# A change to a kernel

A Trainium2 kernel in raw Bass. Each change is traced through the code before it is run; then its result is given, and at the end why.

## The inputs

From the reference program:

~~~python
D_MODEL = 1024
BATCH = 1
SEQ = 128
DEPTH = 2
DEC_BATCH = 1
DEC_SEQ = 256
PAST_LEN = 128
GRID_W = 64
N_EVEN = (DEPTH + 1) // 2
N_ODD = DEPTH // 2
EPS = 1e-6
GLA_HEADS = 4
GLA_DK = 64
GLA_DV = 128
GLA_LOWRANK = 16
GLA_GATE_TEMP = 16.0
GLA_CHUNK = 64
ATT_HEADS = 8
ATT_KV_HEADS = 2
ATT_GROUP = ATT_HEADS // ATT_KV_HEADS
ATT_HD = 64
WINDOW = 128
ATT_BLOCK = 128
ROPE_BASE = 10000.0
ROPE_AXIS_DIMS = ATT_HD // 2
NEG = -1e30
IN_WIDTHS = (GLA_HEADS * GLA_DK, GLA_HEADS * GLA_DK, GLA_HEADS * GLA_DV, GLA_HEADS * GLA_DV,
             ATT_HEADS * ATT_HD, ATT_KV_HEADS * ATT_HD, ATT_KV_HEADS * ATT_HD, 2 * GLA_LOWRANK)
IN_WIDTH = sum(IN_WIDTHS)
IN_SPLITS = tuple(int(v) for v in np.cumsum(IN_WIDTHS)[:-1])
MIX_WIDTH = GLA_HEADS * GLA_DV + ATT_HEADS * ATT_HD
RWKV_HEAD = 64
RWKV_HEADS = D_MODEL // RWKV_HEAD
W_LORA = 64
A_LORA = 64
G_LORA = 128
RWKV_LN_EPS = 64e-5
N_GROUPS = 4
EXP_PER_GROUP = 4
N_EXPERTS = N_GROUPS * EXP_PER_GROUP
TOP_K = 2
~~~

The reference program's inputs, by name, type and shape:

~~~text
x_prompt: float32 [1, 128, 1024]
x_sample: float32 [1, 256, 1024]
c: float32 [1, 1024]
cache_attn_k: float32 [1, 1, 128, 2, 64]
cache_attn_v: float32 [1, 1, 128, 2, 64]
state_gla: float32 [1, 1, 2, 4, 64, 128]
state_rwkv: float32 [1, 1, 2, 16, 64, 64]
c_ctx: float32 [1024]
ada_w: float32 [2, 1024, 6144]
ada_b: float32 [2, 6144]
norm_mix: float32 [2, 1024]
norm_ffn: float32 [2, 1024]
norm_out: float32 [1024]
ev_w_in: float32 [1, 1024, 2336]
ev_w_out: float32 [1, 1024, 1024]
gla_dec_w: float32 [1, 2, 16, 256]
gla_dec_b: float32 [1, 2, 256]
gla_norm: float32 [1, 128]
att_sink: float32 [1, 8]
rw_mu: float32 [1, 6, 1024]
rw_wr: float32 [1, 1024, 1024]
rw_wk: float32 [1, 1024, 1024]
rw_wv: float32 [1, 1024, 1024]
rw_wo: float32 [1, 1024, 1024]
rw_w0: float32 [1, 2, 1024]
rw_w1: float32 [1, 2, 1024, 64]
rw_w2: float32 [1, 2, 64, 1024]
rw_a0: float32 [1, 2, 1024]
rw_a1: float32 [1, 2, 1024, 64]
rw_a2: float32 [1, 2, 64, 1024]
rw_g1: float32 [1, 1024, 128]
rw_g2: float32 [1, 128, 1024]
rw_kk: float32 [1, 1024]
rw_ka: float32 [1, 1024]
rw_rk: float32 [1, 16, 64]
rw_lnx_w: float32 [1, 1024]
rw_lnx_b: float32 [1, 1024]
moe_w_grp: float32 [2, 1024, 4]
moe_b_grp: float32 [2, 4]
moe_w_exp: float32 [2, 1024, 16]
moe_b_exp: float32 [2, 16]
moe_w_gate: float32 [2, 16, 1024, 512]
moe_w_up: float32 [2, 16, 1024, 512]
moe_w_down: float32 [2, 16, 512, 1024]
~~~

## The kernel

This version passes the check below. Parts that the changes do not touch are left out, as marked.

~~~python
from contextlib import ExitStack
import numpy as np
import concourse.bass as bass
from concourse import mybir
F32 = mybir.dt.float32
I32 = mybir.dt.int32
ALU = mybir.AluOpType
ACT = mybir.ActivationFunctionType
AX = mybir.AxisListType.X
P = 128
D = 1024
KC = D // P
CTX, LAT = 128, 256
T = CTX + LAT
STREAMS = ((0, 0, CTX), (1, CTX, T))
TILE = 2048
RING = 6
MC = 6 * KC
HD = 64
CH = 64
NCH = T // CH
GH, GV = 4, 128
AH, AKV = 8, 2
LR = 16
# ... lines 25 to 40 left out
AT_GATE = AT_LORA + 1
AT_WO = AT_GATE + 1
AT_MOE1 = AT_WO + 4
# ... lines 44 to 53 left out
V_DECB = V_GNORM + 1
# ... lines 55 to 64 left out
C_KEEP = C_I64 + CH
# ... lines 66 to 71 left out
def constants():
# ... lines 73 to 86 left out
    for n, s in enumerate(LEVELS):
# ... lines 88 to 101 left out
    row = (t // 64).astype(np.float32)[None, :] * freqs[:, None]
    col = (t % 64).astype(np.float32)[None, :] * freqs[:, None]
    ang = np.concatenate([row, row, col, col], 0)
    put_at = slice(0, HD)
# ... lines 106 to 120 left out
class Order:
    def __init__(self, eng, sem, past=None):
        self.eng, self.sem, self.past, self.n, self.at = eng, sem, past, 0, 0
# ... lines 124 to 129 left out
    def wait(self):
        self.eng.wait_ge(self.sem, self.at + self.n)
        if self.past is not None:
            self.eng.sem_inc(self.past, 1)
    def enter(self, i, per):
        self.start, self.per = self.n, per
        self.at = i * per
    def leave(self, turns):
        assert self.n - self.start == self.per, self.n - self.start
        self.n = self.start + self.per * turns
        self.at = 0
def build(nc, xT, cst, rcst, vec, sinkr, ckT, cv, zgla, zrwkv, wrt, brt, dec2, wa2, wstream,
          yT, kT_out, vT_out, gla_out, rwkv_out):
    ctx = ExitStack()
    def sb(name, words):
        return ctx.enter_context(nc.sbuf_tensor(name, [P, words], F32))
    def sem(name):
        return ctx.enter_context(nc.semaphore(name))
    with ctx:
        ring = sb("ring", RING * TILE)
        XT_ = sb("XT", KC * T)
        HT_ = sb("HT", KC * T)
        C = sb("consts", C_N)
        V = sb("vecs", V_N)
# ... lines 154 to 157 left out
        ps = ctx.enter_context(nc.psum_tensor("ps", [P, 8 * 512], F32))
        XT = XT_[:, :].rearrange("p (k t) -> p k t", k=KC)
# ... lines 160 to 165 left out
        def bank(b, cols=T, at=0):
            return ps[:, b * 512 + at:b * 512 + at + cols]
        def area(at, words, **dims):
            v = A[:, at:at + words]
            if not dims:
                return v
            names = " ".join(dims)
            return v.rearrange(f"p ({names}) -> p {names}", **dims)
        w_in = [sem(f"weight_tile_in_slot{i}") for i in range(RING)]
# ... lines 175 to 178 left out
        def stream(sp, end):
            n = issued[0]
            while n < end:
                if n >= RING and n + RING <= end:
                    turns = (end - n) // RING
                    with sp.Fori(0, turns) as i:
                        for j in range(RING):
                            m = n + j
                            sp.wait_ge(w_used, i * RING + (m - RING + 1))
                            sp.dma_start(ring[:, m % RING * TILE:(m % RING + 1) * TILE],
                                         wstream[bass.ds(i * RING + m, 1)].rearrange("a p n -> (a p) n")
                                         ).then_inc(w_in[m % RING], 16)
                    n += turns * RING
                    continue
                if n >= RING:
                    sp.wait_ge(w_used, n - RING + 1)
                sp.dma_start(ring[:, n % RING * TILE:(n % RING + 1) * TILE], wstream[n]).then_inc(w_in[n % RING], 16)
                n += 1
            issued[0] = n
        def tile_in(pe, n, i=0):
            pe.wait_ge(w_in[n % RING], i * 16 + 16 * (n // RING + 1))
        def tile(n, **dims):
            names = " ".join(dims)
            return ring[:, n % RING * TILE:(n % RING + 1) * TILE].rearrange(f"p ({names}) -> p {names}", **dims)
        def linear(pe, at, chunks, rhs, ready, freed, rhs_wait=None, last_of=2, first=0):
# ... lines 204 to 225 left out
        with nc.Block() as block:
            @block.sync
            def _(sp):
                stream(sp, AT_IN + RING)
            @block.scalar
            def _(act):
# ... lines 232 to 239 left out
                with act.Fori(0, N_ADA // RING) as i:
                    for b in range(RING // 2):
                        act.wait_ge(w_used, i * RING + (2 * b + 2))
                        act.activation(ROWS[0:2, bass.ds(i * (RING * 256) + b * 512, 512)], bank(b, 512)[0:2],
                                       ACT.Copy).then_inc(s_ada_ev, 1)
            @block.tensor
            def _(pe):
                pe.wait_ge(s_cond, 1)
                with pe.Fori(0, N_ADA // RING) as i:
                    for j in range(RING):
                        if j % 2 == 0:
                            pe.wait_ge(s_ada_ev, i * (RING // 2) + (j // 2 + 1))
# ... lines 252 to 257 left out
                pe.wait_ge(s_ada_ev, N_ADA // 2 + RING // 2)
# ... lines 259 to 262 left out
            def _(dve):
                dve.wait_ge(s_small, 48)
                dve.sem_inc(s_ada_ev, RING // 2)
# ... lines 266 to 269 left out
                for l in range(2):
                    for w, vn in ((0, V_NMIX), (1, V_NFFN)):
                        nw = V[:, vn + l * KC:vn + (l + 1) * KC].unsqueeze(2).broadcast_to([P, KC, 2])
                        last = dve.scalar_tensor_tensor(out=gain[:, l, w], in0=mod[:, l, 3 * w + 1], scalar=1.0,
                                                        in1=nw, op0=ALU.add, op1=ALU.mult)
                        dve_o(last)
# ... lines 276 to 278 left out
        def norm_block(l, w, end, save=None):
# ... lines 280 to 282 left out
            with nc.Block() as block:
# ... lines 284 to 287 left out
                def _(act):
# ... lines 289 to 291 left out
                    for k in range(KC):
                        act.wait_ge(s_xn, n * KC + k + 1)
                        if l is None:
                            act_o(act.activation(HT[:, k, :], HT[:, k, :], ACT.Copy,
                                                 scale=V[:, V_NOUT + k:V_NOUT + k + 1]))
                            continue
                        for c, a, b in STREAMS:
                            act_o.inc(act.activation(HT[:, k, a:b], HT[:, k, a:b], ACT.Identity,
                                                     bias=mod[:, l, 3 * w, k, c:c + 1],
# ... lines 301 to 320 left out
        norm_block(0, 0, AT_IN + RING)
        a_ = [0]
        def take(words):
            a_[0] += words
            return a_[0] - words
        QG = area(take(2 * T), 2 * T, c=2, t=T)
        KG = area(take(2 * T), 2 * T, c=2, t=T)
        GVT = area(take(4 * T), 4 * T, h=4, t=T)
        SG = area(take(4 * T), 4 * T, h=4, t=T)
        at_aq = take(8 * T)
        AQK = area(at_aq, 8 * T, h=8, t=T)
        AK = area(take(2 * T), 2 * T, h=2, t=T)
        AVT = area(take(T), T)
        LRT = area(take(T), T)
# ... lines 335 to 343 left out
        with nc.Block() as block:
# ... lines 345 to 363 left out
            def _(act):
                for m in range(19):
                    act.wait_ge(s_in, m + 1)
                    o = bank(m % 8)
                    if m < 2:
                        last = act.activation(QG[:, m, :], o, ACT.Copy, scale=HD ** -0.5)
                    elif m < 4:
                        last = act.activation(KG[:, m - 2, :], o, ACT.Copy)
                    elif m < 8:
                        last = act.activation(GVT[:, m - 4, :], o, ACT.Copy)
                    elif m < 12:
                        last = act.activation(SG[:, m - 8, :], o, ACT.Silu)
                    elif m < 16:
                        h = 2 * (m - 12)
                        act.activation(AQK[0:HD, h, :], o[0:HD], ACT.Copy, scale=HD ** -0.5)
                        last = act.activation(AQK[0:HD, h + 1, :], o[HD:P], ACT.Copy, scale=HD ** -0.5)
                    elif m == 16:
                        act.activation(AK[0:HD, 0, :], o[0:HD], ACT.Copy)
                        last = act.activation(AK[0:HD, 1, :], o[HD:P], ACT.Copy)
                    elif m == 17:
                        last = act.activation(AVT, o, ACT.Copy)
                    else:
                        last = act.activation(LRT[0:2 * LR, :], o[0:2 * LR], ACT.Copy)
                    last.then_inc(s_in_ev, 1)
# ... lines 388 to 390 left out
        assert at_tmp + 10 * LAT + 8 * T <= 30880
        s_rows, s_ldp, s_rope, s_free = sem("value_rows_ready"), sem("decay_products_ready"), sem("rotated_ready"), sem("rope_banks_read")
        s_z, s_l = sem("decay_argument_ready"), sem("decay_log_ready")
        with nc.Block() as block:
            @block.scalar
            def _(act):
# ... lines 397 to 399 left out
                for r in range(2):
                    act.wait_ge(s_rows, r + 1)
                    act_o.inc(act.activation(GVR[:, r], ps[:, 1024 * r:1024 * r + NCH * GV].rearrange(
                        "p (n v) -> p n v", v=GV), ACT.Copy))
                act.wait_ge(s_rows, 3)
                act_o(act.activation(VR, bank(4).rearrange("p (a d) -> p a d", d=P), ACT.Copy))
                act.sem_inc(s_free, 1)
                for r in range(2):
                    for d in range(2):
# ... lines 409 to 411 left out
                        act_o.inc(act.activation(Z_[:, r, d, :], o, ACT.Identity,
                                                 bias=V[:, V_DECB + u:V_DECB + u + 1]))
# ... lines 414 to 421 left out
                act.activation(ef, ef, ACT.Ln, bias=1.0).then_inc(s_l, 1)
            @block.tensor
            def _(pe):
                for r in range(2):
                    for n in range(NCH):
                        for hp in range(2):
                            mm = pe.matmul(ps[HD * hp:HD * hp + HD, 1024 * r + GV * n:1024 * r + GV * (n + 1)],
# ... lines 429 to 476 left out
        with nc.Block() as block:
# ... lines 478 to 480 left out
            def _(pe):
# ... lines 482 to 500 left out
                def mix(u):
# ... lines 502 to 509 left out
                    for a, v in enumerate(vs):
# ... lines 511 to 521 left out
            def _(act):
                def exps(u):
# ... lines 524 to 528 left out
                    act.activation(ST[:, u, 3:4], SINK[:, h:h + 1], ACT.Exp, bias=ST[:, u, 1:2])
                    act.activation(PR[:, u % 2, 0:n], S[:, u % 3, 0:n], ACT.Exp, bias=ST[:, u, 1:2],
                                   accum_out=ST[:, u, 2:3]).then_inc(s_p, 1)
                def store_turned(u):
# ... lines 533 to 536 left out
                    act.activation(PTR[:, u % 2, 0:n], bank(3 + u % 2, n), ACT.Copy).then_inc(s_ptc, 1)
                def store_out(u):
# ... lines 539 to 541 left out
                    act.activation(OT[p0:p0 + HD, 4 + h // 2, t0:t0 + P], bank(5 + u % 2, P)[p0:p0 + HD],
                                   ACT.Copy).then_inc(s_aoc, 1)
# ... lines 544 to 582 left out
        assert a_[0] <= at_aq + 8 * T
# ... lines 584 to 592 left out
        assert a_[0] <= 30880
        LANES = ((0, (2, 3, 4, 5)), (1, (5, 4, 3, 2)), (0, (0, 1)), (1, (1, 0)))
        def lanes_at(s):
            return [(a, d, n[s]) for a, (d, n) in enumerate(LANES) if s < len(n)]
# ... lines 597 to 601 left out
        with nc.Block() as block:
# ... lines 603 to 610 left out
            def _(dve):
# ... lines 612 to 644 left out
                for r in range(2):
                    dve.wait_ge(s_am, r + 1)
                    m = C[:, C_INCL:C_INCL + 2 * CH].rearrange("p (d i) -> p d i", d=2).unsqueeze(2)
                    dve.tensor_tensor(AT[:, r], ps[:, 1024 * r:1024 * r + 2 * T].rearrange("p (d n i) -> p d n i", d=2, n=NCH),
                                      m.broadcast_to([P, 2, NCH, CH]), ALU.mult).then_inc(s_ams, 1)
                    dve.tensor_copy(KDR[:, r], ps[:, 2048 + 1024 * r:2048 + 1024 * r + 2 * T].rearrange(
# ... lines 651 to 662 left out
            def _(act):
# ... lines 664 to 670 left out
                for s in range(4):
                    act.wait_ge(s_go, s + 1)
                    for a, d, n in lanes_at(s):
                        src = ps[:, 0:1024].rearrange("p (x r a i) -> p r x a i", x=2, r=2, a=4)[:, :, :, a, :]
                        dst = OF[:, d].rearrange("p (r x) t -> p r x t", r=2)[:, :, :, CH * n:CH * n + CH]
                        act_o.inc(act.activation(dst, src, ACT.Copy))
# ... lines 677 to 684 left out
            def _(pe):
                pe.wait_ge(s_qk, 1)
                for r in range(2):
                    for which in range(2):
                        for d in range(2):
                            for n in range(NCH):
                                for hp in range(2):
                                    h = slice(HD * hp, HD * hp + HD)
                                    i = slice(CH * n, CH * n + CH)
                                    c = 1024 * r + 2048 * which + T * d + CH * n
                                    o = ps[h, c:c + CH]
# ... lines 696 to 702 left out
                for s in range(4):
# ... lines 704 to 706 left out
                    for r in range(2):
                        for hp in range(2):
                            h = slice(HD * hp, HD * hp + HD)
                            for a, d, n in lanes_at(s):
                                c = ((2 * hp + r) * 4 + a) * CH
                                o = ps[:, c:c + CH]
# ... lines 713 to 715 left out
                    for r in range(2):
                        for hp in range(2):
                            h = slice(HD * hp, HD * hp + HD)
# ... lines 719 to 726 left out
        with nc.Block() as block:
            @block.vector
            def _(dve):
# ... lines 730 to 733 left out
                dve.tensor_scalar(SQ4.rearrange("p (h t) -> p h t", h=4),
                                  ps[:, 0:2048].rearrange("p (h t) -> p h t", h=4)[:, :, 0:T],
# ... lines 736 to 754 left out
        def out_block(l, at, src, end, name):
            s_o, s_oc = sem(name + "_ready"), sem(name + "_added")
            with nc.Block() as block:
# ... lines 758 to 764 left out
                def _(dve):
                    for m in range(KC):
                        dve.wait_ge(s_o, m + 1)
                        for c, a, b in STREAMS:
                            last = dve.scalar_tensor_tensor(out=XT[:, m, a:b], in0=bank(m)[:, a:b],
                                                            scalar=mod[:, l, 2, m, c:c + 1], in1=XT[:, m, a:b],
                                                            op0=ALU.mult, op1=ALU.add)
                        last.then_inc(s_oc, 1)
        out_block(0, AT_OUT, OT, AT_OUT + N_OUT + RING, "mixer0_out")
        def moe_block(l, at, end):
# ... lines 775 to 794 left out
            with nc.Block() as block:
# ... lines 796 to 817 left out
                def _(act):
                    act.wait_ge(s_m, 1)
                    for a in range(3):
                        act_o.inc(act.activation(RW[:, a, 44:48], LG[:, a, 0:4], ACT.Exp, bias=RW[:, a, 40:41],
                                                 accum_out=RW[:, a, 48:49]))
                        act_o.inc(act.activation(RW[:, a, 49:50], RW[:, a, 38:39], ACT.Exp, bias=RW[:, a, 39:40]))
# ... lines 824 to 887 left out
            assert o1 + 12 * CAP + T + D <= 30880
# ... lines 889 to 895 left out
            with nc.Block() as block:
# ... lines 897 to 957 left out
                def gathered_act(act):
                    for a in range(3):
                        act.wait_ge(s_ga, a + 1)
                        act.activation(HR[:, a, :], ps[:, 1024 * a:1024 * a + 1024], ACT.Copy).then_inc(s_hr, 1)
                    def store_gathered(ready):
                        act.wait_ge(s_ga, ready)
                        act.activation(HG[:, 0:4], bank(3, 4 * CAP).rearrange("p (k s) -> p k s", k=4), ACT.Copy)
                        act.activation(HG[:, 4:8], bank(4, 4 * CAP).rearrange("p (k s) -> p k s", k=4),
                                       ACT.Copy).then_inc(s_hg, 1)
                    store_gathered(4)
                    with act.Fori(0, NE) as e:
# ... lines 969 to 973 left out
                        act.activation(SGT[0:CAP, :], bank(2)[0:CAP], ACT.Copy).then_inc(s_sgt, 1)
                        store_gathered(e + 5)
                        for j in range(2):
                            act.wait_ge(s_ou, e * 2 + (j + 1))
                            act.activation(OUTR[0:CAP, 512 * j:512 * j + 512], bank(6 + j, 512)[0:CAP],
                                           ACT.Copy).then_inc(s_ous, 1)
                def gathered_dve(dve):
# ... lines 981 to 996 left out
                    with dve.Fori(0, NE) as e:
                        order.enter(e, 6)
                        dve.wait_ge(s_ga, e + 4)
                        for a in range(3):
                            order.inc(dve.tensor_scalar(SEL[:, a, :], IOTA, RKM[:, a, bass.ds(e + 1, 1)], None, ALU.is_equal))
                            order.inc(dve.tensor_scalar(SELG[:, a, :], IOTA, RKM[:, a, bass.ds(e, 1)],
                                                        GATES[:, a, bass.ds(e, 1)], ALU.is_equal, ALU.mult))
# ... lines 1004 to 1053 left out
                def general_act(act):
                    act.wait_ge(s_tr, 1)
                    act.activation(GT[0:NE, :], bank(1)[0:NE], ACT.Copy).then_inc(s_sgt, 1)
                    for e in range(NE):
                        act.wait_ge(s_ga, e + 1)
                        act.activation(GB[:, e, :], bank(4 + e % 4), ACT.Copy).then_inc(s_hg, 1)
# ... lines 1060 to 1064 left out
                def general_dve(dve):
# ... lines 1066 to 1069 left out
                    with dve.Fori(0, NE) as e:
                        order.enter(e, 4)
                        for f in range(4):
                            dve.wait_ge(s_silu, e * 4 + (f + 1))
                            order(dve.tensor_tensor(SL[:, f % 2, :], SL[:, f % 2, :], bank(2 * (f % 2) + 1), ALU.mult))
                            dve.tensor_tensor(HID[:, f, :], SL[:, f % 2, :],
                                              GB[:, bass.ds(e, 1), :].rearrange("p a t -> p (a t)"),
# ... lines 1077 to 1104 left out
        norm_block(0, 1, AT_MOE0 + RING)
        moe_block(0, AT_MOE0, AT_RKV + RING)
        norm_block(1, 0, AT_RKV + RING)
        a_[0] = 0
        XX = area(take(KC * T), KC * T, k=KC, t=T)
        XM = [area(take(KC * T), KC * T, k=KC, t=T) for _ in range(2)]
        RT, KT, VT, GG = (area(take(KC * T), KC * T, k=KC, t=T) for _ in range(4))
        LH = area(take(2 * T), 2 * T, d=2, t=T)
        WA2 = area(take(2 * D), 2 * D, d=2, k=KC, c=P)
        GHID = area(take(T), T)
        at_top = a_[0]
        assert at_top <= 30880
        s_xx, s_xm, s_pj, s_pjc, s_wa = (sem("shift_ready"), sem("mixed_input_ready"), sem("rwkv_product_ready"),
                                         sem("rwkv_product_stored"), sem("second_factors_in"))
        with nc.Block() as block:
            MIX = (0, 2, 3, 1, 4, 5)
            @block.sync
            def _(sp):
                sp.dma_start(WA2, wa2).then_inc(s_wa, 16)
                stream(sp, AT_WO + 4)
                sp.wait_ge(s_wa, 16)
            @block.vector
            def _(dve):
# ... lines 1128 to 1135 left out
                for x, mu in enumerate(MIX):
                    if x >= 2:
                        dve.wait_ge(s_pj, done[x])
                    for k in range(KC):
                        last = dve.scalar_tensor_tensor(out=XM[x % 2][:, k, :], in0=XX[:, k, :],
                                                        scalar=V[:, V_MU + KC * mu + k:V_MU + KC * mu + k + 1],
                                                        in1=HT[:, k, :], op0=ALU.mult, op1=ALU.add)
                        dve_o.inc(last)
# ... lines 1144 to 1146 left out
            def _(pe):
# ... lines 1148 to 1162 left out
                pe.sem_inc(w_used, 1)
                tile_in(pe, AT_GATE)
                pe.wait_ge(s_xm, 6)
                g1 = ring[:, AT_GATE % RING * TILE:AT_GATE % RING * TILE + D].rearrange("p (k c) -> p k c", k=KC)
                g2 = ring[:, AT_GATE % RING * TILE + D:AT_GATE % RING * TILE + 2 * D]
                pe.wait_ge(s_pjc, 21)
                for k in range(KC):
                    mm = pe.matmul(bank(4), g1[:, k, :], XM[1][:, k, :], start=k == 0, stop=k == KC - 1)
                mm.then_inc(s_pj, 1)
                pe.wait_ge(s_pjc, 29)
                for m in range(KC):
                    pe.matmul(bank(m), g2[:, P * m:P * m + P], GHID, start=True, stop=True).then_inc(s_pj, 1)
                pe.wait_ge(s_pj, 37)
                pe.sem_inc(w_used, 1)
            @block.scalar
            def _(act):
                for m in range(37):
                    act.wait_ge(s_pj, m + 1)
                    if m < 24:
                        last = act.activation((RT, KT, VT)[m // 8][:, m % 8, :], bank(m % 8), ACT.Copy)
                    elif m < 26:
                        last = act.activation(LH[0:HD, m - 24, :], bank(m - 24)[0:HD], ACT.Tanh)
                    elif m < 28:
                        last = act.activation(LH[HD:P, m - 26, :], bank(m - 24)[HD:P], ACT.Copy)
                    elif m == 28:
                        last = act.activation(GHID, bank(4), ACT.Sigmoid)
                    else:
                        last = act.activation(GG[:, m - 29, :], bank(m - 29), ACT.Copy)
                    last.then_inc(s_pjc, 1)
        U2 = 2 * T
        low = 3 * KC * T
        a_[0] = 0
        LDF, BF, ALF, RHOF, BEF, KAF, BCF, KCF, KKAF, KDF, ATF, BTF = (area(take(U2), U2) for _ in range(12))
        assert a_[0] <= low
        a_[0] = at_top
        M1F, M2F, BCRF, KCRF = (area(take(U2), U2) for _ in range(4))
        VRW = area(take(T), T, n=NCH, v=HD)
# ... lines 1200 to 1218 stand in the diff
            return v.rearrange("p (d n i) -> p d n i", d=2, n=NCH)
# ... lines 1220 to 1230 stand in the diff
                "operands_kept", "inverse_level_ready", "level_left_ready", "level_left_stored", "level_right_ready",
                "rhs_ready", "rhs_stored", "solved_ready", "solved_stored", "step_products_ready", "step_out_stored",
                "state_updated", "out_sum_ready", "out_mean_ready", "out_squares_ready", "out_square_sums_ready",
                "out_variance_ready", "out_root_ready", "pair_done", "pair_state_out"))
        s_past = sem("rw_products_past_a_wait")
        pool_o = Order(nc.gpsimd, s_pool, sem("rw_pool_past_a_wait"))
        POOL_PER, DVE_PER = 22, 26
        NMA, NMS, NINV, NLL = 6, 5, 2 * (NLEV + 1), 2 * NLEV
        def two_banks(b):
            return ps[:, 512 * b:512 * b + 1024].rearrange("p (d w) -> p d w", d=2)[:, :, 0:T]
        def by_chunk(v):
            return v.rearrange("p d (n i) -> p d n i", i=CH)
        def msk(at):
            return C[:, at:at + 2 * CH].rearrange("p (d i) -> p d i", d=2).unsqueeze(2).broadcast_to([P, 2, NCH, CH])
        def msk1(at, d):
            return C[:, at + d * CH:at + d * CH + CH].unsqueeze(1).broadcast_to([P, NCH, CH])
        def each_pair(eng, core, prep):
            prep(eng, 0)
            with eng.Fori(0, KC - 1) as c:
                core(eng, c, prep)
            core(eng, KC - 1, None)
        with nc.Block() as block:
            @block.sync
            def _(sp):
                sp.sem_inc(s_po, 16)
                with sp.Fori(0, KC) as c:
                    sp.wait_ge(s_pd, c + 1)
                    sp.dma_start(ZW[:, 0:2], zrwkv[bass.ds(c, 1)].rearrange("r p d v -> (r p) d v")).then_inc(s_si, 16)
# ... lines 1259 to 1274 stand in the diff
                act.wait_ge(s_cu, j + 1)
                act.activation(EW, TW, ACT.Exp)
                act.activation(ALF, ALF, ACT.Exp)
                act.activation(RHOF, BF, ACT.Exp)
                act.activation(BEF, BF, ACT.Exp, scale=-1.0)
                act.activation(BCF, BCF, ACT.Exp).then_inc(s_ex2, 1)
            def prep_pool(pool, j):
                r_, k_ = RKV[:, 0, :], RKV[:, 1, :]
                b, ld = dt(BF), dt(LDF)
                kb, kkb, rb = (v.unsqueeze(1).broadcast_to([P, 2, T]) for v in (k_, KK, r_))
                pool.wait_ge(s_ic, j + 1)
                pool.sem_inc(pool_o.past, 1)
                pool_o(pool.tensor_scalar(KK, k_, PV[:, 4:5], None, ALU.mult))
                pool_o(pool.tensor_tensor(KK2, KK, KK, ALU.mult))
                pool.sem_inc(s_ksq, 1)
                pool.wait_ge(s_sg, j + 1)
                pool.sem_inc(pool_o.past, 1)
                pool_o(pool.tensor_scalar(LDF, LDF, -HALF_DECAY, None, ALU.mult))
                pool.sem_inc(s_ldr, 1)
                pool.wait_ge(s_cum, j + 1)
                pool.sem_inc(pool_o.past, 1)
                pool_o(pool.tensor_copy(TW, dn(BF)[:, :, :, CH - 1]))
                pool_o(pool.tensor_tensor(b[:, 1], ld[:, 1], b[:, 1], ALU.subtract))
                pool_o(pool.tensor_tensor(dn(BF)[:, 1], dn(BF)[:, 1],
                                          TW[:, 1].unsqueeze(2).broadcast_to([P, NCH, CH]), ALU.add))
                pool.wait_ge(s_cc, j + 1)
                pool_o.inc(pool.tensor_tensor(ALF, BF, LDF, ALU.subtract))
                pool_o.inc(pool.tensor_tensor(BCF.rearrange("p (n i) -> p n i", i=CH),
                                              TW.rearrange("p d n -> p (d n)").unsqueeze(2).broadcast_to([P, 2 * NCH, CH]),
                                              BF.rearrange("p (n i) -> p n i", i=CH), ALU.subtract))
                pool_o.wait()
                pool.sem_inc(s_cu, 1)
                pool.wait_ge(s_krr, j + 1)
                pool_o(pool.tensor_tensor(KK, KK, KK2, ALU.mult))
                pool_o(pool.tensor_scalar(KDF, KKAF, -1.0, PV[:, 5:6], ALU.add, ALU.mult))
                pool_o(pool.tensor_scalar(KDF, KDF, 1.0, None, ALU.add))
                pool_o.inc(pool.tensor_tensor(dt(KDF), dt(KDF), kb, ALU.mult))
                pool_o.inc(pool.tensor_tensor(dt(KKAF), dt(KKAF), kkb, ALU.mult))
                pool_o.wait()
                pool.wait_ge(s_ex2, j + 1)
                pool_o.inc(pool.tensor_tensor(dt(ALF), dt(ALF), kkb, ALU.mult))
                pool_o.inc(pool.tensor_tensor(dt(RHOF), dt(RHOF), rb, ALU.mult))
                pool_o.inc(pool.tensor_tensor(KAF, KDF, BEF, ALU.mult))
                pool_o.inc(pool.tensor_tensor(KCF, KDF, BCF, ALU.mult))
                pool_o.wait()
                pool_o.inc(pool.tensor_tensor(BEF, KKAF, BEF, ALU.mult))
                pool_o.inc(pool.tensor_tensor(BCF, KKAF, BCF, ALU.mult))
                pool_o(pool.tensor_tensor(KK, dt(KDF)[:, 0], dt(KDF)[:, 1], ALU.add))
                pool_o(pool.tensor_scalar(KK, KK, 0.5, PV[:, 6:7], ALU.mult, ALU.mult))
                pool_o(pool.tensor_tensor(KK, KK, r_, ALU.mult))
                pool.sem_inc(s_op, 1)
            def prep_dve(dve, j):
                dve.wait_ge(s_ldr, j + 1)
                for d in range(2):
                    last = dve.tensor_tensor_scan(dt(BF)[:, d], C[:, C_KEEP:C_KEEP + T], dt(LDF)[:, d], 0.0,
                                                  ALU.mult, ALU.add)
                last.then_inc(s_cum, 1)
            def prep_dve_root(dve, j):
                dve.wait_ge(s_kr, j + 1)
                dve.reciprocal(KK2, KK2).then_inc(s_krr, 1)
# ... lines 1335 to 1352 stand in the diff
                act.wait_ge(s_pd, c + 1)
                for x, (dst, b, n) in enumerate(((VRW.rearrange("p n v -> p (n v)"), 0, NCH), (BCRF, 5, 2 * NCH),
                                                 (KCRF, 2, 2 * NCH))):
                    act.wait_ge(s_rt, c * 3 + (x + 1))
                    for g, h in enumerate(halves):
                        last = act.activation(dst[h].rearrange("p (n k) -> p n k", k=HD),
                                              ps[0:HD, 512 * b:512 * b + n * P].rearrange("p (n g k) -> p n g k", n=n, g=2)
                                              [:, :, g, :], ACT.Copy)
                    last.then_inc(s_rst, 1)
                act.activation(EWC, EW, ACT.Copy)
                act.activation(LNV, PV[:, 7:9], ACT.Copy)
                act.activation(ALCF, ALF, ACT.Copy)
                act.activation(RHOCF, RHOF, ACT.Copy).then_inc(s_cc, 1)
                if prep:
                    act.wait_ge(s_bon, c + 1)
                    act.wait_ge(s_cc, c + 2)
                    prep(act, c + 1)
                act.wait_ge(s_vs, c + 2)
                act.activation(OD[:, 1], OD[:, 1], ACT.Sqrt).then_inc(s_or, 1)
            def core_dve(dve, c, prep):
                v_ = RKV[:, 2, :]
                dve.wait_ge(s_po, c * 16 + 16)
                dve_o.inc(dve.memset(ZW[:, 2:4], 0.0))
                i64 = C[:, C_I64:C_I64 + CH].unsqueeze(1).broadcast_to([P, NCH, CH])
                for d in range(2):
                    dve.wait_ge(s_ma, c * NMA + (d + 1))
                    a_t = by_chunk(two_banks(0))[:, d]
                    dve.tensor_tensor(dn(ATF)[:, d], a_t, msk1(C_STRICT, d), ALU.mult)
                    dve_o.inc(dve.tensor_tensor(dn(DTF)[:, d], a_t, msk1(C_LEV1T, d), ALU.mult))
                    dve_o.wait()
                    dve.sem_inc(s_ms, 1)
                    dve_o(dve.tensor_tensor(dn(DTF)[:, d], i64, dn(DTF)[:, d], ALU.subtract))
                    dve.transpose(dt(DF)[:, d], dt(DTF)[:, d]).then_inc(s_inv, 1)
                for n, (v, bk, cm) in enumerate(((BTF, 2, C_STRICT), (None, 6, None), (M1F, 4, C_INCL), (M2F, 2, C_INCL))):
                    dve.wait_ge(s_ma, c * NMA + (3 + n))
                    if v is None:
                        dve.tensor_tensor(BON, bank(bk), v_, ALU.mult).then_inc(s_bon, 1)
                    else:
                        dve.tensor_tensor(dn(v), by_chunk(two_banks(bk)), msk(cm), ALU.mult).then_inc(s_ms, 1)
                for n in range(1, NLEV + 1):
                    for d in range(2):
                        dve.wait_ge(s_ll, c * NLL + (2 * n - 1 + d))
                        dve.tensor_tensor(dn(PF)[:, d], by_chunk(two_banks(0))[:, d], msk1(C_LEV + 2 * n * CH, d),
                                          ALU.mult).then_inc(s_ls, 1)
                    for d in range(2):
                        dve.wait_ge(s_lr, c * NLL + (2 * n - 1 + d))
                        last = dve.tensor_tensor(dt(DTF)[:, d], dt(DTF)[:, d], two_banks(2)[:, d], ALU.subtract)
                        if n < NLEV:
                            dve_o(last)
                            last = dve.transpose(dt(DF)[:, d], dt(DTF)[:, d])
                        last.then_inc(s_inv, 1)
# ... lines 1404 to 1407 left out
                for s in range(4):
# ... lines 1409 to 1413 left out
                    dve.tensor_scalar(UU.rearrange("p a v -> p (a v)")[:, 0:w], bank(1, w), -1.0, None,
                                      ALU.mult).then_inc(s_sos, 1)
                    dve.wait_ge(s_st, c * 4 + (s + 1))
                    for a, d, n in ln:
                        last = dve.scalar_tensor_tensor(out=ZW[:, a], in0=ZW[:, a], scalar=EWC[:, d, n:n + 1],
                                                        in1=bank(3, HD, HD * a), op0=ALU.mult, op1=ALU.add)
                    dve_o(last)
                    dve.sem_inc(s_zu, 1)
                    for a, d, n in ln:
                        last = dve.tensor_copy(OD[:, d, CH * n:CH * n + CH], bank(2, CH, CH * a))
                    dve_o(last)
# ... lines 1425 to 1437 left out
                dve.tensor_tensor(OT[:, bass.ds(c, 1), :].rearrange("p a t -> p (a t)"), OD[:, 0],
                                  GG[:, bass.ds(c, 1), :].rearrange("p a t -> p (a t)"), ALU.mult).then_inc(s_pd, 1)
            def core_pe(pe, c, prep):
                chunks = [(d, n) for d in range(2) for n in range(NCH)]
                al, rho, be, ka, alc, rhoc = (dt(v) for v in (ALF, RHOF, BEF, KAF, ALCF, RHOCF))
                by_d = (chunks[:NCH], chunks[NCH:])
                def keep_clock(bk, count=1):
                    for _ in range(count):
                        pe.matmul(bank(bk, 2 * P), ident, C[:, 0:2 * P], start=True, stop=True)
                def each(bk, left, right, some=chunks, warm=None):
                    if warm:
                        keep_clock(*warm)
                    for d, n in some:
                        for h in halves:
                            mm = pe.matmul(bank(bk + d, CH, CH * n)[h], left(h, d, n), right(h, d, n), start=True, stop=True)
                    return mm
                def seg(v):
                    return lambda h, d, n: v[h, d, CH * n:CH * n + CH]
                def mat(v):
                    return lambda h, d, n: dn(v)[h, d, n]
                def turned(v, count, bk):
                    for n in range(count):
                        mm = pe.transpose(ps[0:HD, 512 * bk + P * n:512 * bk + P * n + P], v[:, CH * n:CH * n + CH], ident)
                    mm.then_inc(s_rt, 1)
                wait(pe, s_op, c + 1)
                for d in range(2):
                    each(0, seg(be), seg(al), by_d[d], warm=(7, 1)).then_inc(s_ma, 1)
                each(2, seg(ka), seg(al), warm=(7, 2)).then_inc(s_ma, 1)
                pe.matmul(bank(6), heads, KK, start=True, stop=True).then_inc(s_ma, 1)
                wait(pe, s_vs, c + 1)
                each(4, seg(be), seg(rho), warm=(7, 2)).then_inc(s_ma, 1)
                wait(pe, s_ms, c * NMS + 3)
                turned(RKV[:, 2, :], NCH, 0)
                each(2, seg(ka), seg(rho), warm=(7, 2)).then_inc(s_ma, 1)
                wait(pe, s_bon, c + 1)
                wait(pe, s_ms, c * NMS + 4)
                turned(BCF, 2 * NCH, 5)
                wait(pe, s_ms, c * NMS + 5)
                turned(KCF, 2 * NCH, 2)
                for n in range(1, NLEV + 1):
                    for d in range(2):
# ... lines 1479 to 1492 stand in the diff
                wait(pe, s_si, c * 16 + 16)
                wait(pe, s_cc, c + 2)
                bt, dT, m1, m2, bcr, kcr = (dn(v) for v in (BTF, DTF, M1F, M2F, BCRF, KCRF))
                for s in range(4):
                    ln = lanes_at(s)
                    if s:
                        wait(pe, s_zu, c * 4 + s)
                    for h in halves:
                        for a, d, n in ln:
                            o = bank(0, HD, HD * a)[h]
# ... lines 1503 to 1515 stand in the diff
                    for h in halves:
                        for a, d, n in ln:
                            z = bank(3, HD, HD * a)[h]
                            pe.matmul(z, bcr[h, d, n], UU[h, a], start=True, stop=False)
                            pe.matmul(z, kcr[h, d, n], VRW[h, n], start=False, stop=True)
                            o = bank(2, CH, CH * a)[h]
                            pe.matmul(o, ZW[h, a], rhoc[h, d, CH * n:CH * n + CH], start=True, stop=False)
# ... lines 1523 to 1529 stand in the diff
                pe.matmul(bank(4), heads, OD[:, 0], start=True, stop=True).then_inc(s_mean, 1)
                wait(pe, s_osq, c + 1)
                pe.matmul(bank(5), heads, OD[:, 1], start=True, stop=True).then_inc(s_var2, 1)
            @block.scalar
            def _(act):
# ... lines 1535 to 1540 stand in the diff
                    prep_pool(pool, c + 1)
                    pool_o.leave(KC - 1)
            @block.vector
            def _(dve):
                dve.sem_inc(s_pd, 1)
                dve.sem_inc(s_vs, 1)
                dve.sem_inc(s_cc, 1)
                prep_dve(dve, 0)
                prep_dve_root(dve, 0)
                with dve.Fori(0, KC - 1) as c:
                    dve_o.enter(c, DVE_PER)
                    core_dve(dve, c, prep_dve)
                    dve_o.leave(KC - 1)
                core_dve(dve, KC - 1, None)
            @block.tensor
            def _(pe):
                each_pair(pe, core_pe, prep_pe)
        out_block(1, AT_WO, OT, AT_MOE1 + RING, "mixer1_out")
        norm_block(1, 1, AT_MOE1 + RING)
        moe_block(1, AT_MOE1, N_TILES)
        norm_block(None, 0, N_TILES)
_INS = ["xT", "cst", "rcst", "vec", "sinkr", "ckT", "cv", "zgla", "zrwkv", "wrt", "brt", "dec2", "wa2", "wstream"]
_OUTS = [("yT", (P, KC * T)), ("kT_out", (HD, 2, CTX)), ("vT_out", (P, CTX)), ("gla_out", (2, P, 2, GV)),
         ("rwkv_out", (KC, P, 2, HD))]
def cols(v):
    return np.asarray(v, np.float32).reshape(-1, P).T
def tiles_of(w, width=256):
    k, n = w.shape
    return w.reshape(k // P, P, n // width, width).transpose(2, 1, 0, 3).reshape(n // width, P, -1)
def lay_out(i):
    f = {k: np.asarray(v) for k, v in i.items()}
    h = {}
    x = np.concatenate([f["x_prompt"][0], f["x_sample"][0]], 0)
    h["xT"] = np.ascontiguousarray(x.T.reshape(KC, P, T).transpose(1, 0, 2).reshape(P, KC * T))
    h["cst"] = constants()
    h["rcst"] = router_constants()
    v = np.zeros((P, V_N), np.float32)
    v[:, V_COND:V_COND + 2 * KC] = np.stack([cols(f["c_ctx"]), cols(f["c"][0])], 2).reshape(P, -1)
# ... lines 1579 to 1604 left out
    w = np.zeros((N_TILES, P, TILE), np.float32)
# ... lines 1606 to 1611 left out
    for l, at in ((0, AT_MOE0), (1, AT_MOE1)):
# ... lines 1613 to 1617 left out
    for n, name in enumerate(("rw_wr", "rw_wk", "rw_wv")):
        w[AT_RKV + 4 * n:AT_RKV + 4 * n + 4] = tiles_of(f[name][0])
    lora = np.concatenate([f["rw_w1"][0, 0], f["rw_w1"][0, 1], f["rw_a1"][0, 0], f["rw_a1"][0, 1]], 1)
    w[AT_LORA] = tiles_of(lora)[0]
    w[AT_GATE, :, :D] = tiles_of(f["rw_g1"][0], P)[0]
    w[AT_GATE, :, D:] = f["rw_g2"][0]
    w[AT_WO:AT_MOE1] = tiles_of(f["rw_wo"][0])
# ... lines 1625 to 1642 left out
~~~

## The check

Each version is built for the chip and then run in the instruction-level simulator with its race detector on. The run must end, and the outputs must be finite and agree with the reference within bounds. A version can fail by a data race, a semaphore race, a deadlock, NaN or inf, wrong values, a read of memory that it has not written, or a refusal by the build. The simulator fills memory that was never written with NaN and refuses most reads of bytes that still belong to an earlier tile. The race detector takes semaphore waits and drains, with what follows from them, as order. Queue order serves between TensorE's matmuls and transposes, except in the row-tile case below; on another engine it does not order a compute instruction's write after an earlier compute instruction's read, whatever the distance. It also counts as data races, when nothing orders them, two engines on one PSUM bank and 32-partition quadrant, reads included; two matmuls from different row tiles of one tiling mode into one bank and quadrant; and two Pool instructions in which different Q7 cores both read or both write the same 16 partitions, the cores being counted from each operand's start partition. A wait on an engine's compute instruction covers its earlier compute instructions. Most reads of SBUF or PSUM bytes last written under another tensor's name are refused, padding included.

## Change 1, to the kernel above

~~~diff
--- before.py
+++ after.py
@@ -1200,19 +1200,19 @@
         RKV = area(take(3 * T), 3 * T, x=3, t=T)
         PV = area(take(PAIR_VECS), PAIR_VECS)
         LNV = area(take(2), 2)
-        W2C = area(take(2 * P), 2 * P, d=2, c=P)
+        W2C = area(take(4 * P), 4 * P, g=2, d=2, c=P)
         KK = area(take(T), T)
         TW = area(take(2 * NCH), 2 * NCH, d=2, n=NCH)
         EW = area(take(2 * NCH), 2 * NCH, d=2, n=NCH)
         EWC = area(take(2 * NCH), 2 * NCH, d=2, n=NCH)
         ZW = area(take(4 * HD), 4 * HD, a=4, v=HD)
         RH = area(take(4 * HD), 4 * HD, a=4, v=HD)
-        UU = area(take(4 * HD), 4 * HD, a=4, v=HD)
         BON = GHID
         assert a_[0] <= 30880, a_[0]
         spare = (AT_WO + 4) % RING
-        assert (RING - spare) * TILE >= 5 * U2 and AT_WO % RING >= spare + 2
+        assert 2 * TILE >= 5 * U2 + 4 * HD and AT_WO % RING == spare + 2
         DF, DTF, PF, ALCF, RHOCF = (ring[:, spare * TILE + x * U2:spare * TILE + (x + 1) * U2] for x in range(5))
+        UU = ring[:, spare * TILE + 5 * U2:spare * TILE + 5 * U2 + 4 * HD].rearrange("p (a v) -> p a v", a=4)
         def dt(v):
             return v.rearrange("p (d t) -> p d t", d=2)
         def dn(v):
@@ -1220,11 +1220,11 @@
         OD = dt(PF)
         KK2 = KDF[:, 0:T]
         NLEV = len(LEVELS) - 1
-        (s_ic, s_si, s_lo, s_sg, s_ldr, s_cum, s_ksq, s_kss, s_kr, s_krr, s_cu, s_ex2, s_op, s_ma, s_ms, s_bon, s_rt, s_rst, s_cc, s_inv,
+        (s_w0, s_ic, s_si, s_lo, s_sg, s_ldr, s_cum, s_ksq, s_kss, s_kr, s_krr, s_cu, s_ex2, s_op, s_ma, s_ms, s_bon, s_rt, s_rst, s_cc, s_inv,
          s_ll, s_ls, s_lr, s_rh, s_rhs, s_so, s_sos, s_st, s_os, s_zu, s_osum, s_mean, s_osq, s_var2, s_vs, s_or, s_pd,
          s_po) = (
             sem("rw_" + name) for name in (
-                "pair_inputs_copied", "pair_state_in", "lora_products_ready", "lora_sigmoids_ready",
+                "factor_zeros_set", "pair_inputs_copied", "pair_state_in", "lora_products_ready", "lora_sigmoids_ready",
                 "log_decay_scaled", "log_decay_summed", "kk_squares_ready",
                 "kk_square_sums_ready", "kk_root_ready", "kk_scale_ready", "cumulated_ready", "decay_exps_ready",
                 "operands_ready", "matrices_ready", "matrices_stored", "bonus_stored", "rows_ready", "rows_stored",
@@ -1259,16 +1259,20 @@
                     sp.wait_ge(s_zu, c * 4 + 2)
                     sp.dma_start(rwkv_out[bass.ds(c, 1)].rearrange("r p d v -> (r p) d v"), ZW[:, 2:4]).then_inc(s_po, 16)
                 sp.wait_ge(s_po, 16 * KC + 16)
+            halves = (slice(0, HD), slice(HD, P))
+            def lora(x):
+                return ps[:, 2048 + x * T:2048 + x * T + T]
             def prep_act(act, j):
                 for x, src in enumerate((RT, KT, VT)):
                     act.activation(RKV[:, x, :], src[:, bass.ds(j, 1), :].rearrange("p a t -> p (a t)"), ACT.Copy)
-                act.activation(W2C, WA2[:, :, bass.ds(j, 1), :].rearrange("p d a c -> p d (a c)"), ACT.Copy)
+                for g, h in enumerate(halves):
+                    act.activation(W2C[h, g], WA2[h, :, bass.ds(j, 1), :].rearrange("p d a c -> p d (a c)"), ACT.Copy)
                 act.activation(PV, V[:, bass.ds(j * PAIR_VECS + V_PAIR, PAIR_VECS)], ACT.Copy).then_inc(s_ic, 1)
                 act.wait_ge(s_ic, j + 1)
                 act.wait_ge(s_lo, j + 1)
                 for d in range(2):
-                    act.activation(dt(LDF)[:, d], bank(4 + d), ACT.Sigmoid, bias=PV[:, d:d + 1])
-                    last = act.activation(dt(KKAF)[:, d], bank(6 + d), ACT.Sigmoid, bias=PV[:, 2 + d:3 + d])
+                    act.activation(dt(LDF)[:, d], lora(d), ACT.Sigmoid, bias=PV[:, d:d + 1])
+                    last = act.activation(dt(KKAF)[:, d], lora(2 + d), ACT.Sigmoid, bias=PV[:, 2 + d:3 + d])
                 last.then_inc(s_sg, 1)
                 act.wait_ge(s_kss, j + 1)
                 act.activation(KK2, bank(4), ACT.Sqrt, bias=C[:, C_TINY:C_TINY + 1]).then_inc(s_kr, 1)
@@ -1335,18 +1339,23 @@
             def wait(pe, s, value):
                 pe.wait_ge(s, value)
                 pe.sem_inc(s_past, 1)
-            halves = (slice(0, HD), slice(HD, P))
             def prep_pe_lora(pe, j):
                 wait(pe, s_ic, j + 1)
-                for d in range(2):
-                    for g in range(2):
-                        mm = pe.matmul(bank(4 + 2 * g + d), W2C[halves[g], d], LH[halves[g], d], start=True, stop=True)
+                for g in range(2):
+                    for d in range(2):
+                        a = (2 * g + d) * T
+                        cut = min(T, 512 - a % 512)
+                        for b, e in ((0, cut), (cut, T)):
+                            if b < e:
+                                mm = pe.matmul(ps[:, 2048 + a + b:2048 + a + e], W2C[:, g, d], LH[:, d, b:e],
+                                               start=True, stop=True)
                 mm.then_inc(s_lo, 1)
             def prep_pe_norm(pe, j):
                 wait(pe, s_ksq, j + 1)
                 wait(pe, s_sg, j + 1)
                 pe.matmul(bank(4), heads, KK2, start=True, stop=True).then_inc(s_kss, 1)
             def prep_pe(pe, j):
+                pe.wait_ge(s_w0, 1)
                 prep_pe_lora(pe, j)
                 prep_pe_norm(pe, j)
             def core_act(act, c, prep):
@@ -1479,14 +1488,17 @@
                         wait(pe, s_inv, c * NINV + (2 * n - 1 + d))
                         if n == 1 and d == 0:
                             wait(pe, s_rst, c * 3 + 1)
-                        each(0, mat(ATF), mat(DF), by_d[d], warm=(5, 1 if n > 2 else 0)).then_inc(s_ll, 1)
+                        each(0, mat(ATF), mat(DF), by_d[d], warm=(7, 1) if n > 1 else None).then_inc(s_ll, 1)
                     if n == 1:
+                        wait(pe, s_rst, c * 3 + 2)
+                        keep_clock(7, 3)
                         wait(pe, s_rst, c * 3 + 3)
                     if prep and n == 2:
+                        keep_clock(7, 3)
                         prep_pe_norm(pe, c + 1)
                     for d in range(2):
                         wait(pe, s_ls, c * NLL + (2 * n - 1 + d))
-                        each(2, mat(PF), mat(DTF), by_d[d], warm=(5, 1)).then_inc(s_lr, 1)
+                        each(2, mat(PF), mat(DTF), by_d[d], warm=(7, 1)).then_inc(s_lr, 1)
                     if prep and n == 1:
                         prep_pe_lora(pe, c + 1)
                 wait(pe, s_inv, c * NINV + NINV)
@@ -1503,13 +1515,13 @@
                             pe.matmul(o, alc[h, d, CH * n:CH * n + CH], ZW[h, a], start=True, stop=False)
                             mm = pe.matmul(o, bt[h, d, n], VRW[h, n], start=False, stop=True)
                     mm.then_inc(s_rh, 1)
-                    keep_clock(6, 2)
+                    keep_clock(7, 2)
                     wait(pe, s_rhs, c * 4 + (s + 1))
                     for h in halves:
                         for a, d, n in ln:
                             mm = pe.matmul(bank(1, HD, HD * a)[h], dT[h, d, n], RH[h, a], start=True, stop=True)
                     mm.then_inc(s_so, 1)
-                    keep_clock(6, 2)
+                    keep_clock(7, 2)
                     wait(pe, s_sos, c * 4 + (s + 1))
                     if s:
                         wait(pe, s_os, c * 4 + s)
@@ -1523,7 +1535,7 @@
                             pe.matmul(o, UU[h, a], m1[h, d, n], start=False, stop=False)
                             mm = pe.matmul(o, VRW[h, n], m2[h, d, n], start=False, stop=True)
                     mm.then_inc(s_st, 1)
-                    keep_clock(6, 2)
+                    keep_clock(7, 2)
                 wait(pe, s_osum, c + 1)
                 if prep:
                     wait(pe, s_kr, c + 2)
@@ -1535,6 +1547,10 @@
                 each_pair(act, core_act, prep_act)
             @block.gpsimd
             def _(pool):
+                for g in range(2):
+                    last = pool.memset(W2C[halves[1 - g], g], 0.0)
+                pool_o(last)
+                pool.sem_inc(s_w0, 1)
                 prep_pool(pool, 0)
                 with pool.Fori(0, KC - 1) as c:
                     pool_o.enter(c, POOL_PER)
~~~

### Trace

1. Inventory, in diff order.
   - Areas: `W2C` grows from 256 to 512 words (g, d, c). `UU` leaves area A for `ring` at `spare * TILE + 5 * U2`. The ring assert changes.
   - Semaphores: `s_w0` / "factor_zeros_set" is put first in both lists.
   - Act: `halves` moves up and `lora(x)` is added. `prep_act` fills `W2C[h, g]` per half, and the sigmoids read `lora(...)`.
   - PE prep: `prep_pe_lora` becomes full-row matmuls cut at bank edges. `prep_pe` waits `s_w0`.
   - PE core: warm-up matmuls move from banks 5 and 6 to bank 7. A wait `s_rst >= c*3+2` and two `keep_clock(7, 3)` are added.
   - Pool: two memsets, a `pool_o(last)` and an increment of `s_w0`.

2. Space. `W2C` adds 256 words and `UU` gives back 4·64 = 256, so A's total is unchanged and `assert a_[0] <= 30880` holds as before. In the ring, U2 = 768, 5·768 + 256 = 4096 and 2·2048 = 4096, so the first new assert holds exactly. For the second, spare is (AT_WO+4) mod 6, so AT_WO mod 6 is (spare+2) mod 6. The old test `>= spare + 2` passed, which needs no wrap, so equality holds.

3. Does `UU` share bytes with a live weight tile? It takes words 3840..4095 from slot `spare`, the end of slot spare+1. The WO tiles sit in spare+2..spare+5. The two lower slots held the LORA and GATE tiles, consumed in the earlier block. `stream(sp, AT_WO + 4)` stopped before the tiles that would refill them, and this block's printed sync code issues no `stream`. RHOCF ends at 3840, just where `UU` starts. DVE writes `UU` before `s_sos` and PE reads it after `wait(pe, s_sos, ...)`, under the name ring. These bytes are private to the block.

4. `W2C` contents. `act.activation(W2C[h, g], WA2[h, ...])` writes partitions 0..63 of g=0 and 64..127 of g=1, shape [64, 2, 128] on both sides. `pool.memset(W2C[halves[1 - g], g], 0.0)` writes 64..127 of g=0 and 0..63 of g=1. Together they cover all 512 words on 128 partitions with no overlap, so Act and Pool need no order between them. PE reads after `s_w0 >= 1` and `s_ic >= j+1`. Act never touches the zero halves, so one memset serves all eight pairs. `prep_pe` runs only through `prep(eng, 0)`; the core calls the two inner functions directly, after that first wait on the same PE stream.

5. Could a NaN meet a zero? The moving operand is now `LH[:, d, b:e]` on all 128 partitions. The projection block writes `LH[0:HD, m - 24]` for m = 24, 25 and `LH[HD:P, m - 26]` for m = 26, 27, so both halves of both d are written. LH lies in A past the first 3·KC·T words, which alone are reused below `low`, and before `at_top`. Zero times a finite value adds nothing to the sum.

6. Pool rules. The memsets start at partitions 64 and 0. Counted from the start partition, both use the first four cores, on disjoint partition groups. Later full-width Pool instructions use other cores on 64..127, but `pool_o(last)` waits for the second memset, and that wait covers the first. Both write SBUF, which Pool may do.

7. Does the extra count upset `Order`? `n` is 1 after the memsets and 23 after `prep_pool(pool, 0)`, which makes 22 counted calls (2+1+3+2+5+4+5). `enter` records start = 23. Trip 0 waits for 24 up to 45, trip 6 adds 132, and `leave` sees 45 − 23 = 22 = POOL_PER. Each compute instruction of `prep_pool` still contributes one increment.

8. PSUM layout by hand. Offsets a are 0, 384, 768, 1152, with cuts 384, 128, 256, 384. The pieces are bank 4 [0,384); bank 4 [384,512) and bank 5 [0,256); bank 5 [256,512) and bank 6 [0,128); bank 6 [128,512). No piece crosses a bank and none is empty. Index 2g+d agrees with `lora(d)` for the decay and `lora(2 + d)` for the other factor. Repeated `start=True` in one bank clears bits and not data, as the Trainium skill's PSUM page states; each product is a single matmul, so nothing accumulates onto a cleared bit. All are full-row matmuls, so different row tiles do not share a bank here.

9. `lora(1)` and `lora(2)` are Act reads over a bank edge. The Trainium skill's advanced-details page allows one instruction to read several banks, and the kept code already reads 768 and 1024 words at once.

10. Who last used banks 4, 5, 6 before the in-core lora (n = 1)? DVE's read of 4 and 5 for M1F is behind `s_ms >= c*5+4`. Its bonus read of bank 6 is behind `s_bon >= c+1`. Act's read of `turned(BCF, 2 * NCH, 5)`, banks 5 and 6, ends at `s_rst` = c*3+2, and PE has waited for c*3+3. For c = 0 that is 3; for c = 6 it is 21. All reads are ordered before the writes.

11. While Act reads lora in banks 4..6, what does PE write? For n = 2 it writes banks 0 and 1 through `each(0, ...)`, then bank 7 by `keep_clock`. `prep_pe_norm` next waits `s_sg >= c+2` before bank 4. The first pair has the same wait in `prep_pe`. Bank 6's next writer, `heads, KK`, is behind `s_op`, which follows `s_sg`. In the step loop the printed writes are banks 0 to 3 and 7.

12. Does any engine read bank 7 now? The former reader was `bank(6 + d)` for d = 1, and it is gone. DVE reads `two_banks(0)`, `(2)`, `(4)`, bank 6 and the step banks; Act reads 0, 1, 2, 3, 5, 6 and the lora span. Mean and variance are in banks 4 and 5. A few DVE lines are left out. Bank 7 is printed only as PE scratch, by full-row matmuls in queue order.

13. Waits. `s_rst` 2 then 3 are reached by Act's copies of BCRF and KCRF, whose `s_rt` increments PE issues beforehand. The lr matmuls into banks 2 and 3 still come after value 3. The lora at n = 1 waits `s_ic >= c+2`; Act reaches it after `s_bon` and its own `s_cc`, both due earlier. `prep_act(c+1)` overwrites `W2C` only after the previous `s_lo` wait. No cycle appears.

14. Names: `halves` is defined before its uses in Act, PE and Pool code, and both semaphore lists grow at the same end. The left-out semaphore total cannot be formed; one is added.

15. Weighing: no fault was found. The riskiest new access is the lora span over banks 4 to 6, where `wait(pe, s_rst, c * 3 + 3)` closes the earlier reads and `wait(pe, s_sg, j + 1)` protects Act's own. The version is expected to pass.

Verdict before the run: it passes the check (chance of passing: 89 in 100).

### Result

The version passed the check.

## Why change 1 passed

A near version failed with a data race:

~~~text
PsumBankConflict: PSUM bank conflict (core 0): PE WRITE(ps) and the earlier PE WRITE(ps) both use PSUM bank 5, partitions 0-31, and nothing orders them: the earlier instruction is PE instruction #3201 and engine PE is only synchronized with PE instructions through #3198. PSUM collision: two Tensor Engine matmuls from different row tiles (stationary operands at SBUF partitions 0 and 64, tiling mode 64x128) write the same PSUM bank quadrant (partitions 0-127 and 0-127) without ordering. The PE array runs different row tiles of one tiling mode concurrently; on trn2 this is NRT error 1004 (PSUM_COLLISION) at 4 or more fp32 columns per matmul and silently wrong sums at 1-2 columns.
[cut]
~~~

From that version to this one (the hunks that bear on the fault; 4 others are left out):

~~~diff
--- before.py
+++ after.py
@@ -1201,5 +1201,5 @@
         PV = area(take(PAIR_VECS), PAIR_VECS)
         LNV = area(take(2), 2)
-        W2C = area(take(2 * P), 2 * P, d=2, c=P)
+        W2C = area(take(4 * P), 4 * P, g=2, d=2, c=P)
         KK = area(take(T), T)
         TW = area(take(2 * NCH), 2 * NCH, d=2, n=NCH)
@@ -1265,5 +1266,6 @@
                 for x, src in enumerate((RT, KT, VT)):
                     act.activation(RKV[:, x, :], src[:, bass.ds(j, 1), :].rearrange("p a t -> p (a t)"), ACT.Copy)
-                act.activation(W2C, WA2[:, :, bass.ds(j, 1), :].rearrange("p d a c -> p d (a c)"), ACT.Copy)
+                for g, h in enumerate(halves):
+                    act.activation(W2C[h, g], WA2[h, :, bass.ds(j, 1), :].rearrange("p d a c -> p d (a c)"), ACT.Copy)
                 act.activation(PV, V[:, bass.ds(j * PAIR_VECS + V_PAIR, PAIR_VECS)], ACT.Copy).then_inc(s_ic, 1)
                 act.wait_ge(s_ic, j + 1)
@@ -1347,5 +1348,5 @@
                         for b, e in ((0, cut), (cut, T)):
                             if b < e:
-                                mm = pe.matmul(ps[:, 2048 + a + b:2048 + a + e], W2C[halves[g], d], LH[halves[g], d, b:e],
+                                mm = pe.matmul(ps[:, 2048 + a + b:2048 + a + e], W2C[:, g, d], LH[:, d, b:e],
                                                start=True, stop=True)
                 mm.then_inc(s_lo, 1)
@@ -1355,4 +1356,5 @@
                 pe.matmul(bank(4), heads, KK2, start=True, stop=True).then_inc(s_kss, 1)
             def prep_pe(pe, j):
+                pe.wait_ge(s_w0, 1)
                 prep_pe_lora(pe, j)
                 prep_pe_norm(pe, j)
@@ -1546,4 +1548,8 @@
             @block.gpsimd
             def _(pool):
+                for g in range(2):
+                    last = pool.memset(W2C[halves[1 - g], g], 0.0)
+                pool_o(last)
+                pool.sem_inc(s_w0, 1)
                 prep_pool(pool, 0)
                 with pool.Fori(0, KC - 1) as c:
~~~

The easiest place to break is bank 5 in `prep_pe_lora`. The packed outputs put `g=0, d=1` in its columns 0–255 and `g=1, d=0` in 256–511. The near version multiplied `W2C[halves[g], d]` by `LH[halves[g], d, b:e]`, so the two writes came from 64-row tiles at partitions 0 and 64. Its message names exactly that: bank 5, stationary operands at partitions 0 and 64, mode 64x128. Bank 4 holds only `g=0` pieces and bank 6 only `g=1`, so only bank 5 mixes them.

The rule is in the message and in the Trainium skill's PSUM page: different row tiles of one tiling mode may not write one bank and quadrant at the same time. Queue order does not serve there.

In this version `W2C[:, g, d]` with `LH[:, d, b:e]` spans all 128 rows, so both writes use one row tile. The unused half of each factor contributes zero: Act fills `W2C[h, g]`, Pool sets `W2C[halves[1 - g], g]` to 0.0, and `pe.wait_ge(s_w0, 1)` orders the zeros before the first read. Both halves of `LH` were written earlier.

The kernel before the change also used half-row tiles, but `bank(4 + 2 * g + d)` gave each product its own bank.

On a chip. No chip run of this version is shown, and a pass in the simulator leaves that open.

The trace in hindsight. The forecast was right. Step 8 decided it: "All are full-row matmuls". Steps 4 and 5 supported it with zeros and written `LH` halves.

Step 10 is false in "`turned(BCF, 2 * NCH, 5)`, banks 5 and 6": 12 transposes of 128 words are 1536 words, banks 5, 6 and 7. It is also wrong about the last use of bank 4: `turned(KCF, 2 * NCH, 2)` is 1536 words too, banks 2, 3 and 4, and Act's KCRF copy reads them after DVE's M1F read. The wait for c*3+3 covers that copy, so the step's conclusion stands.

Step 12 is false in "Bank 7 is printed only as PE scratch" and in Act's list "0, 1, 2, 3, 5, 6": Act's BCRF copy also reads bank 7. It did so before the change as well, so `bank(6 + d)` was not the only former reader. The lines that protect it are `wait(pe, s_rst, c * 3 + 2)` before `keep_clock(7, 3)`, and `if n > 1 else None` on the level warm-up.

Step 12 admits left-out DVE lines. The result settles the doubts about lora and bank 7 in the simulator only.

To carry over. When matmul outputs are packed across PSUM bank edges, list for each bank the row tile of every matmul that writes it. When warm-up matmuls move to another bank, multiply out the words of each wide PSUM read to see whether it reaches that bank.
